# A change to a kernel

A Trainium2 kernel in Tile. Each change is traced through the code before it is run; then its result is given, and at the end why.

## The inputs

From the reference program:

~~~python
D_MODEL = 1024
BATCH = 1
SEQ = 2048
DEPTH = 2
DEC_BATCH = 1
DEC_SEQ = 64
PAST_LEN = 256
CHUNK = 64
HEAD_DIM = 64
N_HEADS_A = 16
N_KV_A = 2
WINDOW_A = 128
PAST_CHUNKS_A = WINDOW_A // CHUNK
N_HEADS_B = 16
PAST_CHUNKS_B = 8
REL_CLIP_B = 128
T5_BUCKETS = 32
T5_MAX_DIST = 128
WIDTH_A = N_HEADS_A * HEAD_DIM
WIDTH_B = N_HEADS_B * HEAD_DIM
IN_A = 2 * WIDTH_A + 2 * N_KV_A * HEAD_DIM
IN_B = 2 * WIDTH_B + 2 * N_HEADS_B * HEAD_DIM
EPS = 1e-6
NEG_INF = -1e30
kernel_name = 'hybrid_streaming_swa_sink_chunkband_step'
_drawn_inputs = setup_inputs
def setup_inputs(seed: int = 0) -> dict:
    key = jax.random.key(seed)
    ks = jax.random.split(key, 20)
    f32 = jnp.float32
    la = min(WINDOW_A, PAST_LEN)
    lb = min(PAST_CHUNKS_B * CHUNK, PAST_LEN)
    nrm = lambda k, shape, s=1.0: (jax.random.normal(k, shape, f32) * s).astype(f32)
    return {
        'x_prompt': nrm(ks[0], (BATCH, SEQ, D_MODEL)),
        'x_sample': nrm(ks[1], (DEC_BATCH, DEC_SEQ, D_MODEL)),
        'cache_k_a': nrm(ks[2], (DEC_BATCH, la, N_KV_A, HEAD_DIM)),
        'cache_v_a': nrm(ks[3], (DEC_BATCH, la, N_KV_A, HEAD_DIM)),
        'cache_k_b': nrm(ks[4], (DEC_BATCH, lb, N_HEADS_B, HEAD_DIM)),
        'cache_v_b': nrm(ks[5], (DEC_BATCH, lb, N_HEADS_B, HEAD_DIM)),
        't5_table': nrm(ks[6], (T5_BUCKETS, N_HEADS_A), 0.3),
        'norm_a': 1.0 + nrm(ks[7], (D_MODEL,), 0.02),
        'w_in_a': nrm(ks[8], (D_MODEL, IN_A), D_MODEL ** -0.5),
        'q_norm_a': 1.0 + nrm(ks[9], (HEAD_DIM,), 0.02),
        'k_norm_a': 1.0 + nrm(ks[10], (HEAD_DIM,), 0.02),
        'sinks_a': nrm(ks[11], (N_HEADS_A,), 0.5),
        'w_out_a': nrm(ks[12], (WIDTH_A, D_MODEL), WIDTH_A ** -0.5),
        'norm_b': 1.0 + nrm(ks[13], (D_MODEL,), 0.02),
        'w_in_b': nrm(ks[14], (D_MODEL, IN_B), D_MODEL ** -0.5),
        'q_norm_b': 1.0 + nrm(ks[15], (HEAD_DIM,), 0.02),
        'k_norm_b': 1.0 + nrm(ks[16], (HEAD_DIM,), 0.02),
        'rel_bias_b': nrm(ks[17], (N_HEADS_B, 2 * REL_CLIP_B + 1), 0.3),
        'w_out_b': nrm(ks[18], (WIDTH_B, D_MODEL), WIDTH_B ** -0.5),
    }
def setup_inputs(seed=0):
    import zlib
    import numpy as np
    out = dict(_drawn_inputs(seed))
    spreads = {}
    factors = {'t5_table': 2.804,
     'norm_a': 2.834,
     'q_norm_a': 8.0,
     'sinks_a': 64.0,
     'norm_b': 2.726,
     'q_norm_b': 8.0,
     'rel_bias_b': 4.377}
    for name, (base, spread) in spreads.items():
        noise = np.random.default_rng([zlib.crc32(name.encode()), seed]).standard_normal(out[name].shape)
        drawn = base * np.exp(spread * noise) if base else spread * noise
        out[name] = __import__('jax').numpy.asarray(drawn.astype(out[name].dtype))
    for name, factor in factors.items():
        out[name] = (out[name] * factor).astype(out[name].dtype)
    return out
~~~

## The kernel

This version passes the check below. Parts that the changes do not touch are left out, as marked.

~~~python
import math
from contextlib import ExitStack
import concourse.bass as bass
import concourse.tile as tile
from concourse import mybir
from concourse.masks import make_identity
from concourse._compat import with_exitstack
F32 = mybir.dt.float32
F32R = mybir.dt.float32r
AF = mybir.ActivationFunctionType
ALU = mybir.AluOpType
AX = mybir.AxisListType
P = 128
D = 1024
KC = 8
SEQ = 2048
TS = 64
TOK = SEQ + TS
UT = 256
NU = SEQ // UT
NT = SEQ // P
NO = 8
OT = TOK // NO
HD = 64
CA = 128
CB = 256
EPS = 1e-6
BIG = 1e30
# ... lines 29 to 38 stand in the diff
FR = 0.6
KEEP = [1, 1] + [0] * (NU - 1)
PACE_B = 2.45
PACE_S = 2.9
QY = 1
QS = 0
NS = 4
# ... lines 46 to 78 left out
):
    nc = tc.nc
    cp = ctx.enter_context(tc.tile_pool(name="cp", bufs=1))
    sb = ctx.enter_context(tc.tile_pool(name="sb", bufs=2))
    pp = ctx.enter_context(tc.tile_pool(name="pp", bufs=2, space=bass.MemoryType.PSUM))
    dr = ctx.enter_context(tc.tile_pool(name="dr", bufs=1, space=bass.MemoryType.DRAM))
    uid = [0]
    def const(shape, name, dt=F32):
        return cp.tile(shape, dt, tag=name, name=name)
    def t(tag, shape, bufs=2, dt=F32):
        uid[0] += 1
        return sb.tile(shape, dt, tag=tag, name=f"{tag}_{uid[0]}", bufs=bufs)
    def psum(tag, cols, bufs, pool=None):
        uid[0] += 1
        return (pool or pp).tile([P, cols], F32, tag=tag, name=f"{tag}_{uid[0]}", bufs=bufs)
    scores_pool = [None]
    psum_a = psum_b = lambda tag, cols, bufs: psum(tag, cols, bufs, scores_pool[0])
    load = nc.sync.dma_start
    store = nc.sync.dma_start
    ident = const([P, P], "ident")
# ... lines 99 to 105 stand in the diff
    gain = const([P, 2, KC], "gain")
    load(gain, norms)
    qkg = const([P, 4], "qkg")
    qsc = const([P, 2], "qsc")
    ksc = const([P, 2], "ksc")
    kgr = const([P, 2, 2 * HD], "kgr")
    sink = const([P, 16], "sink")
    nsink = const([P, 16], "nsink")
    tab = const([P, 16], "tab")
    held = {}
# ... lines 116 to 136 left out
        ps = psum("tp", 512, 1)
# ... lines 138 to 158 left out
    BT = const([P, 3 * 640], "BT")
# ... lines 160 to 168 left out
        src = skew[layer, head, 0, 127:128]
        load(near, bass.AP(tensor=src.tensor, offset=src.offset, ap=[[VL - 1, P], [1, 256]]))
# ... lines 171 to 174 left out
    def spread_first():
        row = t("ph", [P, 6, 256], 2, F32R).bitcast(F32).rearrange("p a b -> p (a b)")[:, : 4 * VL]
        src = vec[0, 0]
# ... lines 178 to 184 left out
        src = skew[0, 0, 0, 127:128]
        load(b, bass.AP(tensor=src.tensor, offset=src.offset, ap=[[VL - 1, P], [P * VL, 4], [1, 256]]))
# ... lines 187 to 189 left out
    def copy_caches(i):
        dst, src, n = (
            (ka_s, ck_a_rows[0], 64), (va_s, ck_a_rows[1], 64),
            (kb_s, ck_b_rows[0], 192), (vb_s, ck_b_rows[1], 192),
        )[i]
        behind(store(dst[0:n, :], src[64 : 64 + n, :]).ins, held["last"])
    units = [(u, UT, [(2 * u, 0, P), (2 * u + 1, P, P)]) for u in range(NU)]
    units.append((NU, TS, [(NT, 0, TS)]))
# ... lines 198 to 204 stand in the diff
        def __init__(self):
            self.queue, self.anchors, self.cost, self.lazy = [], {}, 0.0, False
        def put(self, cost, fn, urgent=False, lazy=False):
            it = Item()
            it.fn, it.cost, it.urgent = fn, cost, urgent
            if urgent:
                self.queue.insert(sum(q.urgent for q in self.queue), it)
            else:
                self.queue.append(it)
            self.cost += cost
            if not (self.lazy or lazy):
                self.run(it)
            return it
# ... lines 218 to 220 left out
        def run(self, it):
            if it.fn is None:
                return
            fn, it.fn = it.fn, None
            self.queue.remove(it)
            self.cost -= it.cost
            traced = nc.cur_bb.bb.instructions
            start = len(traced)
            fn()
            for x in traced[start:]:
                a = self.anchors.get(x.engine)
                if a is not None and self.lazy:
                    tc.add_manual_dep(
                        x, a.name,
                        mybir.DependencyInfo(mybir.DependencyClass.NoSync, mybir.DependencyReason.DATA),
                        reason="background",
                    )
# ... lines 238 to 241 left out
        def share(self, least, parts):
            self.drain(max(least, self.cost / parts))
    bg = Background()
    def load_weights(g, *specs):
        chunks, raws = [], []
        for src, C in specs:
# ... lines 248 to 251 left out
        def fetch():
            c = len(raws)
            if c < len(chunks):
                src, C, J, _ = chunks[c]
                if spare and c % 2 and c > WB:
                    raw = t("p", [P, 640], 3)[:, :512]
                else:
                    raw = t("wraw", [P, 512], WB)
                rv = raw.rearrange("p (k c) -> p k c", k=J)
                held["w"] = load(rv, src).ins
                raws.append(rv)
# ... lines 263 to 283 left out
        ws, todo = [], []
        for i, (_, C, J, k0) in enumerate(chunks):
# ... lines 286 to 291 left out
        def emit(m=len(chunks)):
            while len(raws) < min(WB + spare, len(chunks)):
                fetch()
            for _ in range(min(m, len(todo))):
                i, w = todo.pop(0)
                w.item = bg.put(0.66, split(i, w), lazy=filler.n > 0)
        return ws, fetch, emit
    def weights_of(w, k):
        wt, j = w[k]
        bg.run(wt.item)
        return wt.h[:, j, :], wt.l[:, j, :]
# ... lines 303 to 307 left out
    def load_act(src, o, T, squares=False, joint=False, lead=None, cache=None, cached=False):
        x = Item()
        x.parts, x.items, x.squares, x.sum = [], [], [], []
        raws = []
        def kept(c):
            return cache[:, o * 2 * KC + 4 * c * T : o * 2 * KC + 4 * (c + 1) * T]
        if cached:
            for c in range(4):
                xx = t("xx", [P, 4 * OT], XN, F32R)
                held["last"] = load(xx[:, : 4 * T].bitcast(F32), kept(c)).ins
                x.parts.append(parts_of(xx, T, joint))
            return x
# ... lines 320 to 326 stand in the diff
        def split(c):
            def fn():
                if len(raws) <= c:
                    bg.run(x.squares[c - XB])
                rv = raws[c]
                xx = t("xx", [P, 4 * OT], XN, F32R)
                xh, xl = parts = parts_of(xx, T, joint)
                if joint:
                    nc.scalar.copy(xh[:, :, :T], rv)
                    nc.gpsimd.tensor_tensor(xh[:, :, T:], rv, xh[:, :, :T].bitcast(F32), op=ALU.subtract)
                else:
                    nc.scalar.copy(xh, rv)
                    nc.gpsimd.tensor_tensor(xl, rv, xh.bitcast(F32), op=ALU.subtract)
                x.parts.append(parts)
                if cache is not None:
                    store(kept(c), xx[:, : 4 * T].bitcast(F32))
                if not squares:
                    fetch()
            return fn
        def square(c):
            def fn():
                s2 = t("res", [P, 2 * OT], 2)[:, : 2 * T].rearrange("p (k s) -> p k s", k=2)
# ... lines 349 to 355 stand in the diff
                else:
                    x.sum.append(part)
                if joint and c == 3:
                    nc.vector.tensor_copy(x.sum[0][:, T:], x.sum[0][:, :T])
                fetch()
            return fn
        for _ in range(XB):
            fetch()
            if lead is not None:
                lead()
        for c in range(4):
            x.items.append(bg.put(0.52, split(c), lazy=lead is not None and c == 3))
            if squares:
# ... lines 369 to 374 stand in the diff
            bg.run(q2)
        part = x.sum[0]
        _, T, tiles = unit
        for i, (tt, t0, n) in enumerate(tiles):
            nc.tensor.matmul(ps[:, 2 * i : 2 * i + 2], part[:, i * P : (i + 1) * P], ones, start=True, stop=True)
        v = t("ms", [P, 4])
# ... lines 381 to 384 left out
        tt = tiles[0][0]
# ... lines 386 to 390 left out
        )
    def row_scales(unit):
        _, T, tiles = unit
        w = len(tiles)
        tt = tiles[0][0]
        acc = t("ms", [P, 4])
# ... lines 397 to 403 stand in the diff
                nc.scalar.activation(
                    s2[:, 0:512], raw[:, 0:512], AF.Square, scale=1.0 / 32.0,
                    accum_out=acc[:, 2 * i + h : 2 * i + h + 1],
                )
        v = t("ms", [P, 4])
        av = acc[:, : 2 * w].rearrange("p (i e) -> p i e", e=2)
# ... lines 410 to 415 stand in the diff
        for k in range(KC):
            wh, wl = weights_of(w, k)
            xh, xl = xc.parts[k // 2]
            if xl is None:
                if k == 0:
                    nc.tensor.matmul(ps[:, :C], xh[:, k % 2, :], wh, start=True, stop=False)
# ... lines 422 to 424 left out
                cost = 2 * C / 2400
            else:
                xh, xl = (a[:, k % 2, t0 : t0 + n] for a in (xh, xl))
# ... lines 428 to 430 left out
                cost = 3 * C / 2400
            if k < KC - 1:
                yield cost
        res.append(ps)
        return cost
    def evacuate(layer, tt, n, ps, C, G, b=None):
        a = t("pa", [P, 384], 4)
        pieces = [(a[:, : C - G], ps[:, : C - G])]
# ... lines 439 to 445 stand in the diff
            out = a
        sc = rr[layer][:, tt : tt + 1]
        for dst, src in pieces:
            nc.scalar.activation(dst, src, AF.Identity, scale=sc)
        if n < P:
            for dst, src in pieces:
                nc.vector.scalar_tensor_tensor(
# ... lines 453 to 464 stand in the diff
                nc.vector.tensor_tensor_reduce(
                    out=sq[:n, c], in0=src[:, c], in1=src[:, c], op0=ALU.mult, op1=ALU.add,
                    scale=1.0, scalar=HD * EPS, accum_out=fv[:, h : h + 1],
                )
            nc.gpsimd.tensor_tensor(fv, fv, mhalf[:n, :H], op=ALU.pow)
        def scale():
# ... lines 471 to 477 stand in the diff
            e = t("sq", [P, 256], 2)
            nc.scalar.activation(e[:n, :W], g, AF.Tanh, scale=0.5)
            nc.vector.scalar_tensor_tensor(g, e[:n, :W], 1.0, g, op0=ALU.add, op1=ALU.mult)
        return [bg.put(0.3, fn)]
    def split_v(n, src, vt):
        sv = src.rearrange("p (h d) -> p h d", d=HD)
        nc.scalar.copy(vt[:n, :, 0:HD], sv)
# ... lines 485 to 491 stand in the diff
        return bg.put(0.1, fn)
    KA = const([P, SEQ], "KA", F32R)
    KB = const([P, SEQ], "KB", F32R)
    VT = const([P, NT, 2, P], "VT", F32R)
    KSA = const([P, CB + TS], "KSA", F32R)
    KSB = const([P, CB + TS], "KSB", F32R)
    VS = const([P, 3, 2, P], "VS", F32R)
    def split_to(dst_hi, dst_lo, src, scale=None):
# ... lines 500 to 509 left out
        st = t("res", [P, 2 * OT], 2)
        raw, r2, rv = st[:, 0:256], st[:, 128:256], st[:, 256:512]
# ... lines 512 to 537 left out
    class Filler:
# ... lines 539 to 541 left out
        def add(self, prefetch, weights, gen, early=True):
            j = Item()
            j.prefetch, j.weights, j.gen, j.early = prefetch, weights, gen, early
            self.jobs.append(j)
        def step(self):
            if self.gen is None:
# ... lines 548 to 553 left out
                for q in self.x.items:
                    bg.run(q)
                if self.n + 1 < len(self.jobs):
                    nxt = self.jobs[self.n + 1]
                    self.x = nxt.prefetch()
                    if nxt.weights is not None:
                        nxt.weights()
# ... lines 561 to 567 stand in the diff
                self.gen = None
                return self.step()
            self.done += c
            if not self.attending:
                bg.drain(FR * c)
            return True
        def to(self, mark):
            while self.done < mark - 0.01 and self.step():
                pass
    filler = Filler()
    finished = {}
    def layer_a():
        items = []
        st = Item()
        st.w, st.x, st.bias, st.emit = {}, {}, {}, {}
        def add_unit(qd, place, unit):
            u, T, tiles = unit
            mine = []
            for tl in tiles:
                it = Item()
                it.qd, it.unit, it.tile, it.ready, it.todo = qd, unit, tl, False, []
                mine.append(it)
            items.extend(mine)
            def prefetch():
# ... lines 592 to 598 stand in the diff
                st.x[qd, u] = x = load_act(x0, u * UT, T, sums, T == TS, lead, cache, qd > KEEP[u])
                if qd == 0 and u == 0:
                    constants()
                return x
            def weights(*m):
                if qd not in st.emit:
                    (st.w[qd],), _, st.emit[qd] = load_weights(0, (w_qg_a[qd], 512))
                st.emit[qd](*m)
                if qd == 0:
                    for q in st.x[0, 0].squares:
                        bg.run(q)
# ... lines 610 to 691 left out
        for qd in range(4):
# ... lines 693 to 750 left out
        def scores(it):
# ... lines 752 to 762 left out
            K = (KA, KB)[kv]
            if u == NU:
                K = (KSA, KSB)[kv]
# ... lines 766 to 775 left out
            for h in range(4):
                if h % 2 == 0:
                    S = psum_a("sa", 512, 4)
# ... lines 779 to 809 left out
        def values(it):
            qd = it.qd
            tt, t0, n = it.tile
            ph = t("ph", [P, 6, 256], 2, F32R)
            pl = t("pl", [P, 6, 256], 2, F32R)
            hi, lo = [], []
            for c, (vt, kn) in enumerate(it.vts):
                PT = psum_a("sa", 512, 4)
                for h in range(4):
                    transpose(PT[:kn, h * n : (h + 1) * n], it.pe[h // 2][:n, h % 2, c * P : c * P + kn])
                hi.append(ph[:kn, 2 * c : 2 * c + 2, :].rearrange("p a b -> p (a b)")[:, : 4 * n])
                lo.append(pl[:kn, 2 * c : 2 * c + 2, :].rearrange("p a b -> p (a b)")[:, : 4 * n])
                bg.anchor(*split_to(hi[c], lo[c], PT[:kn, : 4 * n]))
            it.hi, it.lo = hi, lo
        def outputs(it):
# ... lines 825 to 827 left out
            O = psum("o", 512, 1)
# ... lines 829 to 867 left out
        J = GT.shape[1]
        gt = t("gt", [P, 256], 1)
        gtv = gt[:, : J * n].rearrange("p (j s) -> p j s", j=J)
        nc.scalar.activation(gtv, GT, AF.Identity, scale=0.5)
        return gtv
    def finish_pairs(Ov, gtv, n, dst):
        J = gtv.shape[1]
# ... lines 875 to 882 left out
    def layer_b():
        its = []
        st = Item()
        st.w, st.x, st.bias, st.emit = {}, {}, {}, {}
        def add_unit(hp, unit):
            u, T, tiles = unit
            it = Item()
            it.hp, it.unit, it.ready = hp, unit, False
            its.append(it)
            last = u == NU
            cols = slice(2 * hp * HD, (2 * hp + 2) * HD)
# ... lines 894 to 929 stand in the diff
        def queries(it):
            for q in it.todo:
                bg.run(q)
            u, T, tiles = it.unit
            gk = ksc[:, 1:2]
# ... lines 935 to 941 stand in the diff
            it.q2 = q2 = low_queries().rearrange("p (h s) -> p h s", h=2)
            if u == NU:
                kd = [a[:, CB : CB + TS] for a in (KSA, KSB)]
            else:
                kd = [a[:, u * UT : (u + 1) * UT] for a in (KA, KB)]
            qt = [tp[r, 0:T] for r in halves]
# ... lines 948 to 951 left out
            def low(hh, rows):
                def fn():
                    nc.vector.scalar_tensor_tensor(
                        q2[rows, hh, :T], qt[hh], qsc[rows, 1:2], q1[rows, hh, :T].bitcast(F32),
                        op0=ALU.mult, op1=ALU.subtract,
                    )
                    nc.vector.scalar_tensor_tensor(
                        kd[hh][halves[1 - hh]], kt[hh], gk[rows], kd[hh][rows].bitcast(F32),
                        op0=ALU.mult, op1=ALU.subtract,
                    )
                    nc.vector.tensor_copy(q1[halves[1 - hh], hh, :T], q1[rows, hh, :T].bitcast(F32))
                return fn
            it.todo = [bg.put(1.0, low(hh, rows), True) for hh, rows in enumerate(halves)]
        def scores(it, i, h):
# ... lines 966 to 986 left out
            S = psum_b("sb", 1024, 2)
# ... lines 988 to 1005 left out
            ex = nc.scalar.activation(
                p[:n, :nk], p[:n, :nk], AF.Exp,
                scale=-1.0, bias=nmh, accum_out=it.sm[:n, 2 * i + h : 2 * i + h + 1],
            )
            bg.anchor(mi, ex)
            if i == len(tiles) - 1 and h == 1:
                w = 2 * len(tiles)
                nc.vector.reciprocal(it.sm[:n, :w], it.sm[:n, :w])
                it.G = G = t("G", [P, 256])
                if last:
                    nc.gpsimd.memset(G[n:, :P], 0.0)
# ... lines 1017 to 1023 stand in the diff
        def values(it, i, h):
            u, T, tiles = it.unit
            last = u == NU
            tt, t0, n = tiles[i]
            if i == 0:
                it.ph[h] = t("ph", [P, 6, 256], 2, F32R)
# ... lines 1030 to 1044 left out
        def outputs(it, h):
# ... lines 1046 to 1051 left out
            else:
                GT = psum("tp", 512, 1)
# ... lines 1054 to 1079 left out
        def pipeline():
# ... lines 1081 to 1085 left out
            filler.to(its[1].mark - 5.12)
            queries(its[0])
            filler.to(its[1].mark)
            filler.attending = True
            prev = pend = None
            for x, it in enumerate(its):
                heads = [(i, h) for h in range(2) for i in range(len(it.unit[2]))]
# ... lines 1093 to 1098 stand in the diff
                    end = max(its[x + 2].mark, min(end, its[x + 3].mark - 1.0 if x + 3 < len(its) else end))
                def goal(s):
                    filler.to(c0 + min((end - c0) * s / (2 * len(heads)), (near - c0) * s / NS))
                for y, (i, h) in enumerate(heads):
                    scores(it, i, h)
                    bg.share(BL, BP_)
                    goal(2 * y + 1)
                    nxt = None
# ... lines 1107 to 1127 left out
    def output_jobs(layer, half, xin, xout):
        st = Item()
        st.x, st.emit = {}, None
        def weights(*m):
            if st.emit is None:
                (st.w,), _, st.emit = load_weights(None, ((w_o_a, w_o_b)[layer][half], 512))
            st.emit(*m)
        def add_unit(j):
# ... lines 1136 to 1142 left out
            def gen():
                oc = st.x.pop(j)
                w = st.w
                for m in range(4):
                    if m % 2 == 0:
                        c = 4 * half + m
                        res = t("res", [P, 2 * OT], 2)
                        rv = res.rearrange("p (k s) -> p k s", k=2)
                        load(rv, xin[:, c : c + 2, o : o + OT])
                    ps = psum("pj", 512, 2)
                    for k in range(KC):
                        oh, ol = (a[:, k % 2, :] for a in oc.parts[k // 2])
                        wh, wl = (a[:, m * P : (m + 1) * P] for a in weights_of(w, k))
                        nc.tensor.matmul(ps[:, :OT], wh, oh, start=k == 0, stop=False)
                        nc.tensor.matmul(ps[:, :OT], wh, ol, start=False, stop=False)
                        nc.tensor.matmul(ps[:, :OT], wl, oh, start=False, stop=k == KC - 1)
                        if k < KC - 1:
                            yield 3 * OT / 2400
# ... lines 1161 to 1166 stand in the diff
                    yield 3 * OT / 2400
            filler.total += 96 * OT / 2400
            filler.add(prefetch, weights if j == 0 else None, gen)
        for j in range(NO):
            add_unit(j)
    with tc.manual_schedule(engines={mybir.EngineType.PE}):
        attend_a = layer_a()
        for half in range(2):
            output_jobs(0, half, x0, x1)
        attend_b = layer_b()
        for half in range(2):
            output_jobs(1, half, x1, y)
        with tc.tile_pool(name="pa", bufs=4, space=bass.MemoryType.PSUM) as scores_pool[0]:
            attend_a()
        with tc.tile_pool(name="pb", bufs=2, space=bass.MemoryType.PSUM) as scores_pool[0]:
            attend_b()
        filler.attending = False
# ... lines 1184 to 1205 left out
def kernel(**inputs):
# ... lines 1207 to 1218 left out
    ins = {}
# ... lines 1220 to 1249 left out
        axis=1,
# ... lines 1251 to 1259 left out
    ins["cv_a"] = a["cache_v_a"][0].reshape(1, P, 2, HD).transpose(1, 0, 2, 3)
    ins["ckt_b"] = a["cache_k_b"][0].reshape(CB, 8, 2 * HD).transpose(1, 2, 0)
    ins["cv_b"] = a["cache_v_b"][0].reshape(2, P, 8, 2, HD).transpose(2, 1, 0, 3, 4)
    ins["ck_a_rows"] = np.stack(
        [a["cache_k_a"][0].reshape(CA, 2 * HD), a["cache_v_a"][0].reshape(CA, 2 * HD)]
    )
# ... lines 1266 to 1272 stand in the diff
        arrays[f"in_{name}_dram"] = arr
        args.append(
            nc.dram_tensor(f"in_{name}_dram", arr.shape, _mybir.dt.from_np(arr.dtype), kind="ExternalInput").ap()
        )
    for i, shape in enumerate(_OUTS):
        args.append(nc.dram_tensor(f"out_{i}_dram", shape, _mybir.dt.float32, kind="ExternalOutput").ap())
# ... lines 1279 to 1286 left out
~~~

## The check

Each version is built for the chip and then run in the instruction-level simulator with its race detector on. The run must end, and the outputs must be finite and agree with the reference within bounds. A version can fail by a data race, a semaphore race, a deadlock, NaN or inf, wrong values, a read of memory that it has not written, or a refusal by the build. The simulator fills memory that was never written with NaN and refuses most reads of bytes that still belong to an earlier tile. Tile gives a tile its slot at its first write; tiles of one tag take their slots in the order in which the code first writes them, while other ready work may be reordered; a deadlock over slots is found when the kernel is built.

## Change 1, to the kernel above

~~~diff
--- before.py
+++ after.py
@@ -29,10 +29,14 @@
 VL = 383
 WB = 3
 XB = 3
+XR = 5
 XN = 7
+PLAIN = 2
+S_FIRST = (6, 7)
 EARLY = 3
 MORE = 4.7
-WN = 13
+WN = 15
+WP = 5
 AVG_A = 5.02
 AL, AP_ = 0.7, 4
 BL, BP_ = 1.8, 4
@@ -99,7 +103,7 @@
     make_identity(nc, ident)
     ones = const([P, 2], "ones")
     nc.vector.memset(ones, 1.0)
-    mhalf = const([P, 4], "mhalf")
+    mhalf = const([P, 16], "mhalf")
     nc.vector.memset(mhalf, -0.5)
     epst = const([P, 2], "epst")
     nc.vector.memset(epst, EPS)
@@ -198,7 +202,8 @@
     order = units[:-2] + [units[-1], units[-2]]
     og = [dr.tile([P, KC, TOK], F32, tag=n, name=n) for n in ("oga", "ogb")]
     x1 = dr.tile([P, KC, TOK], F32, tag="x1", name="x1")
-    xs = [dr.tile([P, 2 * KC * TOK], F32, tag=n, name=n) for n in ("xsa", "xsb")]
+    xs = dr.tile([P, 2 * KC * TOK], F32, tag="xsa", name="xsa")
+    xo = dr.tile([P, 8 * NU + 1, 8 * P], F32, tag="xo", name="xo")
     class Item:
         pass
     class Background:
@@ -320,7 +325,7 @@
         def fetch():
             c = len(raws)
             if c < 4:
-                raw = t("xraw", [P, 2 * OT], XB)
+                raw = t("xraw", [P, 2 * OT], XR)
                 rv = raw[:, : 2 * T].rearrange("p (k s) -> p k s", k=2)
                 held["last"] = load(rv, src[:, 2 * c : 2 * c + 2, o : o + T]).ins
                 raws.append(rv)
@@ -349,7 +354,7 @@
                 sq = nc.scalar.activation(s2, raws[c], AF.Square)
                 if lead is not None and c > 0:
                     behind(sq.ins, held["wh"])
-                part = t("sqr", [P, 2 * T if joint else T], 2)
+                part = t("ev", [P, 256], 4)[:, : 2 * T if joint else T]
                 nc.vector.tensor_tensor(part[:, :T], s2[:, 0], s2[:, 1], op=ALU.add)
                 if x.sum:
                     nc.vector.tensor_tensor(x.sum[0][:, :T], x.sum[0][:, :T], part[:, :T], op=ALU.add)
@@ -369,6 +374,42 @@
                 x.squares.append(bg.put(0.7, square(c), lazy=lead is not None and c > 0))
         return x
     rr = [const([P, NT + 1], f"rms{l}") for l in range(2)]
+    kept = {}
+    def sums_of(t0, n):
+        u = t0 // UT
+        if u not in kept:
+            if u < 4:
+                kept[u] = t("ev", [P, 256], 4)
+            elif u < 6:
+                kept[u] = t("row", [P, VL], 2)
+            else:
+                kept[u] = BT[:, 512 + UT * (u - 6) :]
+        return kept[u][:, t0 % UT : t0 % UT + n]
+    def add_squares(half, m, o, rv):
+        s2 = t("p", [P, 640], 3)[:, : 2 * OT].rearrange("p (k s) -> p k s", k=2)
+        nc.scalar.activation(s2, rv, AF.Square)
+        if half or m == 3:
+            nc.vector.tensor_tensor(s2[:, 0], s2[:, 0], s2[:, 1], op=ALU.add)
+        cut = (o // UT + 1) * UT
+        for t0, t1 in ((o, cut), (cut, o + OT)):
+            a, b = (s2[:, k, t0 - o : t1 - o] for k in range(2))
+            acc = sums_of(t0, t1 - t0)
+            if half or m == 3:
+                b = acc
+            nc.vector.tensor_tensor(acc, a, b, op=ALU.add)
+            if half == 1 and m == 3 and t0 == SEQ:
+                nc.vector.tensor_copy(sums_of(TOK, TS), sums_of(SEQ, TS))
+    def scales_of(t0, t1):
+        ps = psum("o", 512, 1)
+        w = t1 - t0
+        for i in range(w):
+            tok = (t0 + i) * P
+            nc.tensor.matmul(ps[:, 2 * i : 2 * i + 2], sums_of(tok, P), ones, start=True, stop=True)
+        v = t("f", [P, 16], 3)[:, :w]
+        nc.vector.tensor_scalar(
+            v, ps[:, : 2 * w].rearrange("p (i e) -> p i e", e=2)[:, :, 0], 1.0 / D, EPS, op0=ALU.mult, op1=ALU.add
+        )
+        nc.gpsimd.tensor_tensor(rr[1][:, t0:t1], v, mhalf[:, :w], op=ALU.pow)
     def token_scales(layer, unit, x, ps):
         for q, q2 in zip(x.items, x.squares):
             bg.run(q)
@@ -397,7 +438,7 @@
         for i, (_, t0, n) in enumerate(tiles):
             r0 = (tt + i) * P
             for h in range(2):
-                raw = t("xraw", [P, 2 * OT], XB)
+                raw = t("xraw", [P, 2 * OT], XR)
                 for d in range(0, P, n):
                     load(raw[d : d + n, 0:512], x0_rows[r0 : r0 + n, 512 * h : 512 * h + 512])
                 s2 = t("res", [P, 2 * OT], 2)
@@ -410,6 +451,179 @@
         nc.gpsimd.tensor_tensor(v[:, :w], av[:, :, 0], av[:, :, 1], op=ALU.add)
         nc.gpsimd.tensor_tensor(v[:, :w], v[:, :w], epst[:, :w], op=ALU.add)
         nc.gpsimd.tensor_tensor(rr[0][:, tt : tt + w], v[:, :w], mhalf[:, :w], op=ALU.pow)
+    def project_b(e, n, xc, w, res):
+        ps = psum("pj", 512, 2)
+        for k in range(KC):
+            wh, wl = weights_of(w, k)
+            if n < P:
+                xk = xc.joint[:, k]
+                if k == 0:
+                    nc.tensor.matmul(ps, xk, wh, start=True, stop=False)
+                nc.tensor.matmul(ps[:n], xk[:, :n], wl, start=False, stop=False)
+                if k > 0:
+                    nc.tensor.matmul(ps, xk, wh, start=False, stop=k == KC - 1)
+                cost = 2 * 512 / 2400
+            else:
+                xh, xl = (a[:, k % 4] for a in xc.op["A%d%d" % (e + 1, k // 4 + 1)])
+                nc.tensor.matmul(ps, xh, wh, start=k == 0, stop=False)
+                nc.tensor.matmul(ps, xh, wl, start=False, stop=False)
+                nc.tensor.matmul(ps, xl, wh, start=False, stop=k == KC - 1)
+                cost = 3 * 512 / 2400
+            if k < KC - 1:
+                yield cost
+        res.append(ps)
+        return cost
+    PIECE = dict(P1="11", P6="T2", P2="21", P7="T3", P5="T1", P4="T4", P3="22")
+    OPERAND = dict(P1="A11", P6="S2", P2="A12", P7="S3", P5="S1", P4="A22", P3="S4")
+    SLOT = {n: i for i, n in enumerate(("A11", "A12", "A21", "A22", "S1", "S2", "S3", "S4"))}
+    def block_weights(src):
+        w = {n: [Item(), Item()] for n in PIECE.values()}
+        raw, todo, emitted = {}, [], []
+        def fetch():
+            order_ = [(b, a) for b in ("11", "12", "22", "21") for a in range(2)]
+            for x, (b, a) in enumerate(order_):
+                r = t("wraw", [P, 512], WB) if x < WB else t("xraw", [P, 2 * OT], XR)
+                rv = r[:, :512].rearrange("p (k c) -> p k c", k=2)
+                c = 256 * (int(b[1]) - 1)
+                held["w"] = load(rv, src[2 * (int(b[0]) - 1) + a][:, :, c : c + 256]).ins
+                raw[b, a] = rv
+        def g(i, a, j):
+            k = 4 * (i - 1) + 2 * a + j
+            return gain[:, 1, k : k + 1]
+        def piece(n, a, b, scaled):
+            def fn():
+                q = w[n][a]
+                q.h = wh = t("wh", [P, 1, 512], WN, F32R)[:, 0].rearrange("p (k c) -> p k c", k=2)
+                q.l = wl = t("wl", [P, 1, 512], WN, F32R)[:, 0].rearrange("p (k c) -> p k c", k=2)
+                rv = raw[b, a]
+                if not scaled:
+                    nc.scalar.copy(wh, rv)
+                    nc.vector.tensor_tensor(wl, rv, wh.bitcast(F32), op=ALU.subtract)
+                    return
+                for j in range(2):
+                    s = g(int(b[0]), a, j)
+                    nc.scalar.activation(wh[:, j], rv[:, j], AF.Identity, scale=s)
+                    nc.vector.scalar_tensor_tensor(
+                        wl[:, j], rv[:, j], s, wh[:, j].bitcast(F32), op0=ALU.mult, op1=ALU.subtract
+                    )
+            return 0.8, fn, w[n][a]
+        def mix(dst, src_, other, a, op):
+            def fn():
+                for j in range(2):
+                    nc.vector.scalar_tensor_tensor(
+                        raw[dst, a][:, j], raw[src_, a][:, j], g(int(src_[0]), a, j), raw[other, a][:, j],
+                        op0=ALU.mult, op1=op,
+                    )
+            return 0.6, fn, None
+        def scaled_12(a):
+            def fn():
+                for j in range(2):
+                    nc.scalar.activation(raw["12", a][:, j], raw["12", a][:, j], AF.Identity, scale=g(1, a, j))
+            return 0.6, fn, None
+        two = range(2)
+        todo += [piece("11", a, "11", True) for a in two]
+        todo += [f(a) for a in two for f in (scaled_12, lambda a: mix("12", "22", "12", a, ALU.subtract))]
+        todo += [mix("11", "11", "12", a, ALU.add) for a in two]
+        todo += [piece("T2", a, "11", False) for a in two]
+        todo += [piece("21", a, "21", True) for a in two]
+        todo += [mix("21", "21", "11", a, ALU.subtract) for a in two]
+        todo += [piece("T3", a, "12", False) for a in two]
+        todo += [mix("11", "22", "11", a, ALU.subtract) for a in two]
+        todo += [piece("T1", a, "11", False) for a in two]
+        todo += [piece("T4", a, "21", False) for a in two]
+        todo += [piece("22", a, "22", True) for a in two]
+        def emit(m=len(todo)):
+            if not raw:
+                fetch()
+            for _ in range(min(m, len(todo))):
+                cost, fn, q = todo.pop(0)
+                b = bg.put(cost, fn, lazy=filler.n > 0)
+                emitted.append(b)
+                if q is not None:
+                    q.upto = len(emitted)
+        def parts(n, k):
+            q = w[n][k // 2]
+            for b in emitted[: q.upto]:
+                bg.run(b)
+            return q.h[:, k % 2], q.l[:, k % 2]
+        return parts, emit
+    def product(ps, xc, parts, p, start):
+        xh, xl = xc.op[OPERAND[p]]
+        for k in range(4):
+            wh, wl = parts(PIECE[p], k)
+            nc.tensor.matmul(ps[:, :256], xh[:, k], wh, start=start and k == 0, stop=False, skip_group_check=not start)
+            nc.tensor.matmul(ps[:, :256], xh[:, k], wl, start=False, stop=False, skip_group_check=not start)
+            nc.tensor.matmul(ps[:, :256], xl[:, k], wh, start=False, stop=k == 3, skip_group_check=not start)
+            if k < 3:
+                yield 3 * 256 / 2400
+    def operand(xx):
+        v = xx[:, : 8 * P].rearrange("p (e k s) -> p e k s", e=2, k=4)
+        return v[:, 0], v[:, 1]
+    def load_b(unit, hp):
+        u, T, tiles = unit
+        x = Item()
+        x.op, x.items = {}, []
+        def cached(n, i):
+            xx = t("xx", [P, 4 * OT], XN, F32R)
+            held["last"] = load(xx[:, : 8 * P].bitcast(F32), xo[:, i]).ins
+            return xx
+        def split(xx, xh, xl, rv, i):
+            nc.scalar.copy(xh, rv)
+            nc.gpsimd.tensor_tensor(xl, rv, xh.bitcast(F32), op=ALU.subtract)
+            store(xo[:, i], xx[:, : 8 * P].bitcast(F32))
+        if T == TS:
+            if hp:
+                x.joint = cached("J", 8 * NU)[:, : 8 * P].rearrange("p (k s) -> p k s", k=8)
+                return x
+            raw = t("xraw", [P, 2 * OT], XR)[:, :512].rearrange("p (k s) -> p k s", k=8)
+            held["last"] = load(raw, x1[:, :, SEQ:TOK]).ins
+            def fn():
+                xx = t("xx", [P, 4 * OT], XN, F32R)
+                x.joint = v = xx[:, : 8 * P].rearrange("p (k s) -> p k s", k=8)
+                split(xx, v[:, :, :TS], v[:, :, TS:], raw, 8 * NU)
+            x.items.append(bg.put(0.52, fn))
+            return x
+        names = ("A11", "A12", "A21", "A22")
+        raw = {}
+        def raws():
+            for e in range(2):
+                for i in range(2):
+                    r = t("xraw", [P, 2 * OT], XR)[:, :512].rearrange("p (k s) -> p k s", k=4)
+                    held["last"] = load(r, x1[:, 4 * i : 4 * i + 4, u * UT + e * P : u * UT + e * P + P]).ins
+                    raw["A%d%d" % (e + 1, i + 1)] = r
+        def part(n, src, keep):
+            def fn():
+                xx = t("xx", [P, 4 * OT], XN, F32R)
+                xh, xl = operand(xx)
+                split(xx, xh, xl, raw[src], 8 * u + SLOT[n])
+                if keep:
+                    x.op[n] = xh, xl
+            return fn
+        def sums():
+            for dst, a, b, op in (
+                ("A22", "A21", "A22", ALU.add), ("A21", "A11", "A21", ALU.subtract),
+                ("A11", "A22", "A11", ALU.subtract), ("A12", "A12", "A11", ALU.subtract),
+            ):
+                def fn(dst=dst, a=a, b=b, op=op):
+                    nc.vector.tensor_tensor(raw[dst], raw[a], raw[b], op=op)
+                bg.put(0.6, fn)
+            for n, src in (("S1", "A22"), ("S3", "A21"), ("S2", "A11"), ("S4", "A12")):
+                bg.put(0.52, part(n, src, False))
+        if hp == 0:
+            raws()
+            x.items = [bg.put(0.52, part(n, n, True)) for n in names]
+            if u in S_FIRST:
+                sums()
+        elif hp < PLAIN:
+            for n in names:
+                x.op[n] = operand(cached(n, 8 * u + SLOT[n]))
+            if u not in S_FIRST:
+                raws()
+                sums()
+        else:
+            for n in OPERAND.values():
+                x.op[n] = operand(cached(n, 8 * u + SLOT[n]))
+        return x
     def project(tile_, xc, w, C, res, ps=None):
         tt, t0, n = tile_
         ps = ps or psum("pj", 512, 2)
@@ -439,7 +653,7 @@
         if G:
             out = a
             if b is None:
-                b = t("pb", [P, 256], 5)
+                b = t("pb", [P, 256], 6)
                 out = a, b
             pieces.append((b[:, :G], ps[:, C - G : C]))
         else:
@@ -453,12 +667,20 @@
                     dst[:n], src[:n], sc[:n], dst[n:], op0=ALU.mult, op1=ALU.add
                 )
         return out
-    def head_norm(n, src):
+    def head_norm(n, src, whole=False):
         H = src.shape[1] // HD
         f = []
+        def squares_whole():
+            sq = t("sq", [P, 256], 2)
+            f.append(t("f", [P, 16], 3)[:, :4])
+            fv = f[0][:n, :H]
+            nc.scalar.activation(sq[:n, : H * HD], src, AF.Square)
+            nc.vector.tensor_reduce(fv, sq[:n, : H * HD].rearrange("p (h d) -> p h d", d=HD), axis=AX.X, op=ALU.add)
+            nc.vector.tensor_scalar(fv, fv, HD * EPS, 1.0, op0=ALU.add, op1=ALU.mult)
+            nc.gpsimd.tensor_tensor(fv, fv, mhalf[:n, :H], op=ALU.pow)
         def squares():
             sq = t("sq", [P, 256], 2)
-            f.append(t("f", [P, 4], 3))
+            f.append(t("f", [P, 16], 3)[:, :4])
             fv = f[0][:n, :H]
             for h in range(H):
                 c = slice(h * HD, (h + 1) * HD)
@@ -471,7 +693,7 @@
             fv = f[0][:n, :H]
             sv = src.rearrange("p (h d) -> p h d", d=HD)
             nc.vector.tensor_tensor(sv, sv, fv.unsqueeze(2).to_broadcast([n, H, HD]), op=ALU.mult)
-        return [bg.put(0.15 * H, squares, True), bg.put(0.1 * H, scale, True)]
+        return [bg.put(0.15 * H, squares_whole if whole else squares, True), bg.put(0.1 * H, scale, True)]
     def gate(n, g):
         def fn():
             W = g.shape[1]
@@ -485,7 +707,7 @@
         nc.gpsimd.tensor_tensor(vt[:n, :, HD:P], sv, vt[:n, :, 0:HD].bitcast(F32), op=ALU.subtract)
     def store_kv(layer, n, kn, v, kdst, vdst):
         def fn():
-            ko = t("ko", [P, 2 * HD], 1)
+            ko = t("sq", [P, 256], 2)[:, : 2 * HD]
             nc.gpsimd.tensor_tensor(ko[:n], kn, kgr[:n, layer, :], op=ALU.mult)
             store(kdst, ko[:n])
             store(vdst, v)
@@ -561,7 +783,7 @@
                 if self.n + EARLY < len(self.jobs):
                     nxt = self.jobs[self.n + EARLY]
                     if nxt.weights is not None and nxt.early:
-                        nxt.weights(WN - 8)
+                        nxt.weights(WP)
                 self.gen = self.jobs[self.n].gen()
             c = next(self.gen, None)
             if c is None:
@@ -592,7 +814,7 @@
                 lead = None
                 if qd == 0 and u == 0:
                     (st.wkv, st.w[0]), lead, st.emit[0] = load_weights(0, (w_kv_a, 256), (w_qg_a[0], 512))
-                cache = None if qd < KEEP[u] else xs[0]
+                cache = None if qd < KEEP[u] else xs
                 sums = qd == 0 and u < 2
                 if qd == 0 and u > 1:
                     row_scales(unit)
@@ -894,36 +1116,152 @@
             def prefetch():
                 for j in range(NO):
                     assert finished["x1", j] == 2 or j * OT >= u * UT + T
-                st.x[hp, u] = x = load_act(x1, u * UT, T, hp == 0, T == TS, None, xs[1], hp > 0)
+                st.x[hp, u] = x = load_b(unit, hp)
                 return x
             def weights(*m):
                 if hp not in st.emit:
-                    (st.w[hp],), _, st.emit[hp] = load_weights(1, (w_in_b[hp], 512))
+                    if hp < PLAIN:
+                        (st.w[hp],), _, st.emit[hp] = load_weights(1, (w_in_b[hp], 512))
+                    else:
+                        st.w[hp], st.emit[hp] = block_weights(w_in_b[hp])
                 st.emit[hp](*m)
+            def take_qk(e, pr):
+                n = tiles[e][2]
+                it.prs[e] = pr
+                it.todo += head_norm(n, pr[:n, 0:256], True)
+            def take_vg(e, v, g):
+                tt, _, n = tiles[e]
+                split_v(n, v[:n], VS[:, 2] if last else VT[:, tt])
+                it.gate[e] = g
+                it.todo += gate(n, g[:n])
+            def keep_kv(e, v):
+                tt, _, n = tiles[e]
+                kn = it.prs[e][:n, 128:256]
+                if last:
+                    it.todo.append(store_kv(1, n, kn, v[:n], kb_s[192:256, cols], vb_s[192:256, cols]))
+                elif tt >= NT - 4:
+                    o = (tt - (NT - 4)) * P
+                    it.todo.append(store_kv(1, n, kn, v[:n], kb_p[o : o + P, cols], vb_p[o : o + P, cols]))
             def gen():
                 xc = st.x.pop((hp, u))
-                it.prs, it.todo = [], []
-                it.gate = t("pb", [P, 2, P], 5)
+                it.prs, it.gate, it.todo = {}, {}, []
+                if hp == 0 and unit is order[0]:
+                    scales_of(0, 12)
+                if hp == 0 and unit is order[1]:
+                    scales_of(12, NT + 1)
+                gt = t("pb", [P, 256], 6).rearrange("p (e d) -> p e d", e=2)
                 for e, (tt, t0, n) in enumerate(tiles):
                     out = []
-                    c = yield from project((tt, t0, n), xc, st.w[hp], 512, out)
-                    if hp == 0 and e == 0:
-                        token_scales(1, unit, xc, psum("pj", 512, 2))
-                    pr = evacuate(1, tt, n, out[0], 512, P, it.gate[:, e])
-                    it.prs.append(pr)
-                    v, kn = pr[:n, 256:384], pr[:n, 128:256]
-                    split_v(n, v, VS[:, 2] if last else VT[:, tt])
-                    it.todo += head_norm(n, pr[:n, 0:256]) + gate(n, it.gate[:n, e])
-                    if last:
-                        it.todo.append(store_kv(1, n, kn, v, kb_s[192:256, cols], vb_s[192:256, cols]))
-                    elif tt >= NT - 4:
-                        o = (tt - (NT - 4)) * P
-                        it.todo.append(store_kv(1, n, kn, v, kb_p[o : o + P, cols], vb_p[o : o + P, cols]))
+                    c = yield from project_b(e, n, xc, st.w[hp], out)
+                    pr = evacuate(1, tt, n, out[0], 512, P, gt[:, e])
+                    take_qk(e, pr)
+                    take_vg(e, pr[:, 256:384], gt[:, e])
+                    keep_kv(e, pr[:, 256:384])
                     it.ready = e == len(tiles) - 1
                     yield c
-            filler.total += 8 * (6 if T == UT else 2) * 512 / 2400
+            def gen_sample():
+                xc = st.x.pop((hp, u))
+                it.prs, it.gate, it.todo = {}, {}, []
+                parts = st.w[hp]
+                cost = 2 * 256 / 2400
+                n = TS
+                sc = rr[1][:, NT : NT + 1]
+                def run(ps, name, k0, start):
+                    for k in range(4):
+                        wh, wl = parts(name, k)
+                        xk = xc.joint[:, k0 + k]
+                        if start and k == 0:
+                            nc.tensor.matmul(ps[:, :256], xk, wh, start=True, stop=False)
+                        nc.tensor.matmul(
+                            ps[:n, :256], xk[:, :n], wl, start=False, stop=False, skip_group_check=not start
+                        )
+                        if not (start and k == 0):
+                            nc.tensor.matmul(
+                                ps[:, :256], xk, wh, start=False, stop=k == 3, skip_group_check=not start
+                            )
+                        if k < 3:
+                            yield cost
+                A, B = psum("pj", 512, 2), psum("pj", 512, 2)
+                yield from run(A, "11", 0, True)
+                p1 = t("ev", [P, 256], 4)
+                nc.scalar.activation(p1, A[:, :256], AF.Identity, scale=sc)
+                nc.vector.tensor_tensor(p1[:n], p1[:n], p1[n:], op=ALU.add)
+                yield cost
+                yield from run(B, "T1", 0, True)
+                yield cost
+                yield from run(A, "21", 4, False)
+                pr = t("pa", [P, 384], 4)
+                nc.scalar.activation(pr[:, :256], A[:, :256], AF.Identity, scale=sc)
+                nc.vector.scalar_tensor_tensor(
+                    pr[:n, :256], A[:n, :256], sc[:n], pr[n:, :256], op0=ALU.mult, op1=ALU.add
+                )
+                take_qk(0, pr)
+                yield cost
+                yield from run(B, "22", 4, False)
+                vg = t("pb", [P, 256], 6)
+                nc.scalar.activation(vg, B[:, :256], AF.Identity, scale=sc)
+                nc.vector.scalar_tensor_tensor(
+                    vg[:n], B[:n, :256], sc[:n], vg[n:], op0=ALU.mult, op1=ALU.add
+                )
+                nc.vector.tensor_tensor(vg[:n], vg[:n], p1[:n], op=ALU.add)
+                take_vg(0, vg[:, 0:P], vg[:, P : 2 * P])
+                keep_kv(0, vg[:, 0:P])
+                it.ready = True
+                yield cost
+            def gen_blocks():
+                xc = st.x.pop((hp, u))
+                it.prs, it.gate, it.todo = {}, {}, []
+                parts = st.w[hp]
+                cost = 3 * 256 / 2400
+                r0, r1 = (rr[1][:, tl[0] : tl[0] + 1] for tl in tiles)
+                def scaled(ps, r):
+                    a = t("ev", [P, 256], 4)
+                    nc.scalar.activation(a, ps[:, :256], AF.Identity, scale=r)
+                    return a
+                A, B = psum("pj", 512, 2), psum("pj", 512, 2)
+                yield from product(A, xc, parts, "P1", True)
+                p1, s1 = scaled(A, r0), scaled(A, r1)
+                yield cost
+                yield from product(B, xc, parts, "P6", True)
+                p6 = scaled(B, r0)
+                nc.gpsimd.tensor_tensor(p6, p1, p6, op=ALU.add)
+                yield cost
+                yield from product(A, xc, parts, "P2", False)
+                pr = t("pa", [P, 384], 4)
+                nc.scalar.activation(pr[:, :256], A[:, :256], AF.Identity, scale=r0)
+                take_qk(0, pr)
+                yield cost
+                yield from product(B, xc, parts, "P7", False)
+                p7 = scaled(B, r1)
+                nc.gpsimd.tensor_tensor(p7, s1, p7, op=ALU.add)
+                yield cost
+                A = psum("pj", 512, 2)
+                yield from product(A, xc, parts, "P5", True)
+                vg = t("pb", [P, 256], 6)
+                nc.vector.scalar_tensor_tensor(vg, A[:, :256], r1, p7, op0=ALU.mult, op1=ALU.add)
+                take_vg(1, vg[:, 0:P], vg[:, P : 2 * P])
+                v1 = vg
+                yield cost
+                yield from product(B, xc, parts, "P4", False)
+                pr = t("pa", [P, 384], 4)
+                nc.vector.scalar_tensor_tensor(pr[:, :256], B[:, :256], r1, s1, op0=ALU.mult, op1=ALU.add)
+                take_qk(1, pr)
+                keep_kv(1, v1[:, 0:P])
+                yield cost
+                yield from product(A, xc, parts, "P3", False)
+                vg = t("pb", [P, 256], 6)
+                nc.vector.scalar_tensor_tensor(vg, A[:, :256], r0, p6, op0=ALU.mult, op1=ALU.add)
+                take_vg(0, vg[:, 0:P], vg[:, P : 2 * P])
+                keep_kv(0, vg[:, 0:P])
+                it.ready = True
+                yield cost
+            if T < UT:
+                it.cost = 8 * 2 * 512 / 2400
+            else:
+                it.cost = (8 * 6 * 512 if hp < PLAIN else 7 * 12 * 256) / 2400
+            filler.total += it.cost
             it.mark = filler.total
-            filler.add(prefetch, weights if u == 0 else None, gen)
+            filler.add(prefetch, weights if u == 0 else None, gen if hp < PLAIN else gen_blocks if T == UT else gen_sample)
         for hp in range(8):
             for unit in order:
                 add_unit(hp, unit)
@@ -935,7 +1273,8 @@
             if u == 1:
                 load_cache(ckt_b[it.hp], cv_b[it.hp], CB, True)
             tp = psum("tp", 512, 1)
-            for pr, (tt, t0, n) in zip(it.prs, tiles):
+            for e, (tt, t0, n) in enumerate(tiles):
+                pr = it.prs[e]
                 for j in range(2):
                     transpose(tp[:, j * UT + t0 : j * UT + t0 + P], pr[:, j * P : (j + 1) * P])
             it.q1 = q1 = t("q1", [P, 2, UT], 2, F32R)
@@ -1017,7 +1356,7 @@
                 for e in range(len(tiles)):
                     nc.gpsimd.tensor_tensor(
                         G[:n, e * P : (e + 1) * P].rearrange("p (h d) -> p h d", d=HD),
-                        it.gate[:n, e].rearrange("p (h d) -> p h d", d=HD),
+                        it.gate[e][:n].rearrange("p (h d) -> p h d", d=HD),
                         it.sm[:n, 2 * e : 2 * e + 2].unsqueeze(2).to_broadcast([n, 2, HD]),
                         op=ALU.mult,
                     )
@@ -1093,6 +1432,8 @@
                 c0 = filler.done
                 end, near = c0 + (PACE_B if len(heads) == 4 else PACE_S) * len(heads), 1e9
                 if x + 2 < len(its):
+                    if its[x + 2].hp >= PLAIN and len(heads) == 4:
+                        end = c0 + 0.875 * PACE_B * len(heads)
                     near = its[x + 2].mark
                     if len(its[x + 1].unit[2]) + len(its[x + 2].unit[2]) < 4:
                         near += MORE
@@ -1161,6 +1502,8 @@
                     nc.vector.tensor_tensor(rv[:, m % 2], ps[:, :OT], rv[:, m % 2], op=ALU.add)
                     if m % 2:
                         store(xout[:, c : c + 2, o : o + OT], rv)
+                        if layer == 0:
+                            add_squares(half, m, o, rv)
                     if m == 3:
                         key = ("x1", "y")[layer], j
                         finished[key] = finished.get(key, 0) + 1
@@ -1266,7 +1609,7 @@
     ins["ck_b_rows"] = np.stack(
         [a["cache_k_b"][0].reshape(CB, D), a["cache_v_b"][0].reshape(CB, D)]
     )
-    nc = _bacc.Bacc("TRN2", target_bir_lowering=False, num_devices=1)
+    nc = _bacc.Bacc("TRN2", target_bir_lowering=False, num_devices=1, dynamic_dma_scratch_size=1024)
     arrays, args = {}, []
     for name, arr in ins.items():
         arr = np.ascontiguousarray(arr)
~~~

### Trace

1. Hunks in order.
- Constants: `XR = 5`, `PLAIN = 2`, `S_FIRST`, `WN` 13→15, `WP = 5`.
- `mhalf` 4→16 columns.
- DRAM: `xs` becomes one tile; `xo` [P, 65, 1024] is new.
- `xraw` gets `XR` slots; `sqr` becomes `ev` [P,256]×4.
- New `sums_of`, `add_squares`, `scales_of` (tags `ev`, `row`, `p`, `f`, PSUM `o`, and `BT` from column 512).
- New `project_b`, `block_weights`, `product`, `load_b` (`wh`, `wl`, `wraw`, `xraw`, `xx`, `xo`).
- `pb` 5→6, `head_norm(whole)`, `f` to 16 columns, `ko` moved to `sq`.
- `nxt.weights(WP)`; layer A uses `xs`.
- Layer B generators `gen`, `gen_sample`, `gen_blocks` (`pj`, `ev`, `pa`, `pb`).
- `it.prs[e]`, `it.gate[e]`, pacing, the `add_squares` call, and DMA scratch set to 1024.

2. Space per partition.
- Growth: `xraw` 2·528·4 = 4224; `wh` and `wl` 2·2·2048 = 8192; `pb` 1024; `ev` 4096; `f` 144; `mhalf` 48. Sum 17728.
- Removed: `sqr` 2048, `ko` 512. Net 15168.
- If the scratch was 16384 (the Trainium skill's SBUF page gives 16 KiB as the carveout), dropping to 1024 returns 15360. The net is covered before padding. The visible DMAs use `nc.sync`, which needs no software ring.

3. `add_squares` ranges. For job j, o = 264j and cut = 256(j+1).
- j=0: (0,256),(256,264). j=3: (792,1024),(1024,1056). j=7: (1848,2048),(2048,2112).
- Half 0, m=1 writes acc = a+b, so there is no read before the first write. At m=3, `s2[:,0]` takes both squares and adds acc. Half 1 always adds.
- `sums_of(TOK, TS)`: 2112//256 = 8, offset 64, so the copy fills columns 64:128 of unit 8 for the 128-wide stationary read.
- `BT` pieces: 512:768, 768:1024, 1024:1152 of 1920. All written before being read.

4. Can something else overwrite the sums? `ev` holds four kept tiles. Visible earlier users are layer-A squares for u<2, finished long before. `row` and `BT` have users in omitted lines, so the print does not decide their contents at that moment. Visible order: attend_b first runs `filler.to(its[1].mark - 5.12)`. A plain unit costs 10.24, so this point is half-way into unit 1, whose generator has already called `scales_of(12, NT + 1)`, before `queries(its[0])`. No fault follows from printed lines.

5. `scales_of`: w=12 gives 24 PSUM columns, w=5 gives 10. Each two-column matmul has start=True. By the Trainium skill's PSUM page that clears bits, not data, so earlier pairs remain. Token tiles 0..11 need units 0..5, tiles 12..16 units 6..8. All layer-0 output jobs precede layer B in the filler. The `pow` uses `mhalf[:, :12]`, within 16.

6. Operand algebra in `load_b`. A22←A21+A22 = S1; A21←A11−A21 = S3; A11←S1−A11 = S2; A12←A12−S2 = S4. The parts read S1 from A22, S3 from A21, S2 from A11, S4 from A12: consistent. For hp=0 the plain copies are queued before the sums, and the sums stay in queue order.

7. Weight algebra.
- 12←g·B12, then g·B22−that = T3.
- 11←g·B11+T3 = T2 (the unmixed piece "11" was taken before).
- 21←g·B21−T2 = T4, after piece "21".
- 11←g·B22−T2 = T1.
- `parts` runs every emitted item up to `q.upto`, so a mix never comes after a later piece. The indexing of `w_in_b[hp]` as [4][P,2,512] rests on a host layout that is left out.

8. Products. C11 = r0(P1+P2). C22 = r1·P5 + (r1·P1 + r1(P6+P7)). C21 = r1(P6+P7+P4) + r1·P1, with T4 = B21−T2 the right sign. C12 = r0(P5+P3) + r0(P1+P6). All four match the seven-product scheme.

9. PSUM reopening. P2 into `A` has start=False after stop=True and a ScalarE read. The skill says `last_mm` has no effect and engine reads leave the bits, so P2 accumulates. `skip_group_check` is on there. `A` and `B` use separate `pj` banks; the third `psum("pj")` waits only for the first `A`, whose last reader is the `pr` activation. No cycle.

10. Sample. A = x·B11 + x·B21 gives q,k. B = x1·T1 + x2·B22, plus `p1` = x1·B11, gives x1·B12 + x2·B22. Rows 64:128 carry the low part and are folded in. `pr` columns 256:384 are never read, as transposes take j=0,1.

11. Legality of `nc.vector.tensor_tensor(p1[:n], p1[:n], p1[n:])`: two SBUF inputs at partitions 0 and 64. The VectorE page says the vendor back end refuses differing start partitions and warns of a hang with a later instruction lacking a wait. Tile adds that wait outside critical sections. That back-end check also covers a pointer scalar, and the passing `dst[:n], src[:n], sc[:n], dst[n:]` already has SBUF inputs at 0 and 64, so this build evidently does not apply it. Some risk stays.

12. `xo` bounds and names. Largest index 8·7+7 = 63, with 64 for the joint tile; `xx` has 1056 columns for 1024. A pieces are stored at hp=0 and loaded at hp=1. S pieces for u 6,7 are stored at hp=0, the others at hp=1, and read at hp=2, nine jobs later. A lagging background queue would expose unwritten DRAM, but `bg.share` in attend_b drains it meanwhile.

13. Slots.
- `xraw` takes five weight raws fetched three jobs ahead of hp=2 u0, at unit 6 of hp=1. Units 6, 8 and 7 load no raws at hp=1: 6 and 7 thanks to `S_FIRST`, 8 because its joint tile is cached. Unit 5's raws await only background work.
- `wh`: 14 live plus the two early "11" pieces = 16 against 15. The sixteenth waits for the last unit's P1, which needs nothing later.
- `xx`: seven per block unit in product order, so each load waits on an earlier product.

14. `pb`: could a gate tile of x+3 stall PE before x's last scores? Live tiles x, x+1, x+2 = 6. The next `vg` comes after P5, 6.4 into the unit. Before scores y=3, s=6, progress is at most 0.75·(end−c0). With c0 one short of `its[x+2].mark`, that is about 5.4 into x+3. With a sample among x+1, x+2 only five are live. `pa` has the same shape: four live, next needed 3.84 in. No cycle.

15. `head_norm` whole: sum of squares + HD·EPS, then power −0.5, same as before. `it.gate[e][:n]` and `it.prs[e]` are set for every tile of the unit in every generator before `queries`.

16. Weighing: no certain fault was found. The riskiest new accesses are the sums parked in `BT` and `row`, closed for the visible part by the half-way mark in attend_b. Next are the `p1` fold, closed by the existing mixed-partition instruction, and slot pressure on `wh` and `xx`. The forecast is that the version passes.

Verdict before the run: it passes the check (chance of passing: 75 in 100).

### Result

The version passed the check. It also gave the right result on a Trainium2 chip.

## Why change 1 passed

A near version was refused by the build:

~~~text
ValueError: Not enough space for pool "sb" with 171.9375 kb per partition, max_allocated=0 in MemoryType.SB. There was 171.6875 kb per partition left
  Pool allocated at kernel.py:86
  line 1605, in kernel: hybrid_encoder_kernel(tc, *args)
~~~

From that version to this one (the hunks that bear on the fault; 6 others are left out):

~~~diff
--- before.py
+++ after.py
@@ -394,6 +405,6 @@
         for i in range(w):
             tok = (t0 + i) * P
-            nc.tensor.matmul(ps[:, 2 * i : 2 * i + 2], sums_of(tok, tok + P), ones, start=True, stop=True)
-        v = t("f", [P, 32], 3)[:, :w]
+            nc.tensor.matmul(ps[:, 2 * i : 2 * i + 2], sums_of(tok, P), ones, start=True, stop=True)
+        v = t("f", [P, 16], 3)[:, :w]
         nc.vector.tensor_scalar(
             v, ps[:, : 2 * w].rearrange("p (i e) -> p i e", e=2)[:, :, 0], 1.0 / D, EPS, op0=ALU.mult, op1=ALU.add
@@ -662,5 +673,5 @@
         def squares_whole():
             sq = t("sq", [P, 256], 2)
-            f.append(t("f", [P, 32], 3)[:, :4])
+            f.append(t("f", [P, 16], 3)[:, :4])
             fv = f[0][:n, :H]
             nc.scalar.activation(sq[:n, : H * HD], src, AF.Square)
@@ -670,5 +681,5 @@
         def squares():
             sq = t("sq", [P, 256], 2)
-            f.append(t("f", [P, 32], 3)[:, :4])
+            f.append(t("f", [P, 16], 3)[:, :4])
             fv = f[0][:n, :H]
             for h in range(H):
@@ -697,5 +708,5 @@
     def store_kv(layer, n, kn, v, kdst, vdst):
         def fn():
-            ko = t("ko", [P, 2 * HD], 1)
+            ko = t("sq", [P, 256], 2)[:, : 2 * HD]
             nc.gpsimd.tensor_tensor(ko[:n], kn, kgr[:n, layer, :], op=ALU.mult)
             store(kdst, ko[:n])
~~~

The tightest place is the space of pool `sb`. The near version asked for 171.9375 KiB with 171.6875 left, so it was 256 bytes over. Two edits between the versions shrink it. `ko` was `t("ko", [P, 2 * HD], 1)`, a tag of its own of 512 bytes, and is now `t("sq", [P, 256], 2)[:, : 2 * HD]`, a view of an existing tag. `f` goes from 32 to 16 columns in three slots, which saves 192 bytes. The `f` edit alone would leave 64 bytes too many; the `ko` line alone is enough. Together they free 704 bytes, so about 448 remain.

The sums of squares get no tag of their own: they lie in `ev` tiles, a tag that takes the place of `sqr` and that step 2 counts in full, in `row` tiles, and in `BT` from column 512. On the side of the budget, `dynamic_dma_scratch_size=1024` likely supplies the room. If the scratch was 16 KiB, as the Trainium skill's page on SBUF has it, 15360 bytes return against a net growth of 15168.

The rule, that a pool must fit in what is left per partition, comes from the message. The arithmetic comes from the code. The hunks also change `sums_of(tok, tok + P)` to `sums_of(tok, P)`. In this version the second argument is a width. The message does not report this change, and no run shown tests it alone.

The trace in hindsight. The forecast was right. Step 2 decided it: 17728 less 2560 is 15168, under 15360, and it counted `ko` among the removals. It left the old scratch size as a condition and stopped at a margin of 192 bytes; the message is consistent with that sum. 

Steps 4, 7 and 13 rest partly on left-out lines or layouts, and step 11 infers the builder's behaviour. The result settles the doubts over `row` and `BT`, the `xo` reads and the slots of `wh`, `xx` and `pb` for this build. The right result on the chip settles the `p1[:n], p1[n:]` fold for that run. The last step did not rank space among the risks, though it was the narrowest margin.

To carry over. When a change adds slots to several tags of a nearly full SBUF pool, sum bytes times slots for every altered tag, including small ones such as a 512-byte tile, and set the net against what any change of DMA scratch returns.
